# A change to a kernel

A Trainium2 kernel in Tile. Each change is traced through the code before it is run; then its result is given, and at the end why.

## The inputs

From the reference program:

~~~python
D_MODEL = 1024
BATCH = 1
SEQ = 256
DEPTH = 1
HEAD_DIM = D_MODEL // 16
GLA_HEADS = 4
GLA_DK = HEAD_DIM // 2
GLA_DV = HEAD_DIM
GLA_GATE_RANK = 16
GLA_GATE_TAU = 16.0
GLA_CHUNK = 64
CONV_CH = 4 * HEAD_DIM
CONV_GROUPS = 4
CONV_WIDTH = 31
DIFF_HEADS = 4
DIFF_D = HEAD_DIM
Q_BLOCK = 128
D_MIX = GLA_HEADS * GLA_DV + CONV_CH + DIFF_HEADS * 2 * DIFF_D
IN_SPLITS = (GLA_HEADS * GLA_DK, GLA_HEADS * GLA_DK, GLA_HEADS * GLA_DV, GLA_GATE_RANK,
             GLA_HEADS * GLA_DV, 2 * CONV_CH, DIFF_HEADS * 2 * DIFF_D,
             DIFF_HEADS * 2 * DIFF_D, DIFF_HEADS * 2 * DIFF_D)
N_IN = sum(IN_SPLITS)
N_GROUPS = 4
EXPERTS_PER_GROUP = 4
N_EXPERTS = N_GROUPS * EXPERTS_PER_GROUP
TOP_K = 2
D_EXPERT = D_MODEL // 4
EPS = 1e-6
DEPTH_2 = 2
HEAD_DIM_2 = D_MODEL // 16
NSA_HEADS = 8
NSA_KV_GROUPS = 2
FOX_HEADS = 4
MOBA_HEADS = 4
MIX_WIDTH = (NSA_HEADS + FOX_HEADS + MOBA_HEADS) * HEAD_DIM_2
ROPE_DIM = HEAD_DIM_2 // 4
ROPE_THETA = 500000.0
CMP_LEN = 32
def setup_inputs(seed=0):
    out = dict(first_inputs(seed))
    for name, value in second_inputs(seed + 1).items():
        if name != "x":
            out[name + "_2"] = value
    return out
def setup_inputs(seed=0):
    import zlib
    import numpy as np
    out = dict(_drawn_inputs(seed))
    spreads = {}
    factors = {'gla_norm_g': 5.258,
     'conv_norm_g': 5.446,
     'conv_norm_b': 8.0,
     'diff_qnorm_g': 2.752,
     'diff_knorm_g': 2.942,
     'diff_lq2': 8.0,
     'diff_subln_g': 2.906,
     'router_group_b': 6.696,
     'router_expert_b': 7.85,
     'norm_g_2': 3.64,
     'b_ada_2': 6.119,
     'fox_fbias_2': 64.0,
     'cmp_pos_2': 7.072}
    for name, (base, spread) in spreads.items():
        noise = np.random.default_rng([zlib.crc32(name.encode()), seed]).standard_normal(out[name].shape)
        drawn = base * np.exp(spread * noise) if base else spread * noise
        out[name] = __import__('jax').numpy.asarray(drawn.astype(out[name].dtype))
    for name, factor in factors.items():
        out[name] = (out[name] * factor).astype(out[name].dtype)
    return out
~~~

## The kernel

This version passes the check below. Parts that the changes do not touch are left out, as marked.

~~~python
import math
from contextlib import ExitStack
import numpy as np
import concourse.bacc as bacc
import concourse.bass as bass
import concourse.tile as tile
from concourse import mybir
F32 = mybir.dt.float32
F32R = mybir.dt.float32r
BF = mybir.dt.bfloat16
I32 = mybir.dt.int32
U8 = mybir.dt.uint8
AF = mybir.ActivationFunctionType
OP = mybir.AluOpType
AX = mybir.AxisListType
PSUM = bass.MemoryType.PSUM
P = 128
S = 256
D = 1024
NC = 8
# ... lines 21 to 26 left out
RINGS = (4, 5)
DFF = 2816
NFF = DFF // P
# ... lines 30 to 62 left out
def _constants():
# ... lines 64 to 94 left out
    comb = np.zeros((P, 32), f)
# ... lines 96 to 125 left out
_QPERM = np.concatenate([np.arange(64) + 64 * (g * 4 + r) for r in range(4) for g in range(2)])
def prepare(inp):
# ... lines 128 to 159 left out
    n2 = [c2["q"][_QPERM], np.concatenate([c2["kc"], c2["ks"], c2["kw"]]), np.concatenate([c2["mq"], c2["mk"]]),
# ... lines 161 to 185 left out
class Net:
    def __init__(self, nc, tc, ap, out, es):
        self.nc, self.tc, self.ap, self.out = nc, tc, ap, out
        self.n = 0
        self.es = es
        pool = lambda name, bufs, **k: es.enter_context(tc.tile_pool(name=name, bufs=bufs, **k))
        self.ps_pool = pool("ps", 2, space=PSUM)
        self.kp = pool("const", 1)
        self.w_es = es.enter_context(ExitStack())
        self.rings(4, 4)
        self.hl_p = pool("hl", 1)
# ... lines 197 to 200 left out
        self.m1_p = self.m1_es.enter_context(tc.tile_pool(name="m1const", bufs=1))
        self.es = es
# ... lines 203 to 210 left out
    def rings(self, raw, split):
        self.w_es.close()
        pool = lambda name, bufs: self.w_es.enter_context(self.tc.tile_pool(name=self.nm(name), bufs=bufs, side="right"))
        self.raw_p, self.hi_p, self.lo_p = pool("raw", raw), pool("hi", split), pool("lo", split)
# ... lines 215 to 217 left out
    def t(self, pool, shape, dt=F32, tag="t", bufs=None):
        k = {} if bufs is None else {"bufs": bufs}
        return pool.tile(shape, dt, tag=tag, name=self.nm(tag), **k)
    def ps(self, ring="a"):
# ... lines 222 to 224 left out
        return self.t(self.ps_pool, [P, 512], F32, "ps" + ring, bufs=1 if ring in "nm" else 2)
    def phase(self, name):
        es = ExitStack()
        mp = es.enter_context(self.tc.tile_pool(name=name, bufs=1))
        return es, lambda shape, tag, bufs=1, dt=F32: self.t(mp, shape, dt, tag, bufs)
    def w256(self):
        return self.t(self.wk, [P, 256], F32, "w256")
    def w512(self):
        return self.t(self.wk, [P, 512], F32, "w512", bufs=4)
# ... lines 234 to 246 stand in the diff
        nc = self.nc
        out = []
        n = -(-nk * wid // 1024)
        per = -(-nk // n)
        for k0 in range(0, nk, per):
            k1 = min(nk, k0 + per)
            F = (k1 - k0) * wid
            hi = self.t(self.hi_p, [P, 1024], F32R, "hi")
            lo = self.t(self.lo_p, [P, 1024], F32R, "lo")
            src = raw[:, k0 * wid:k1 * wid]
            for f in range(0, F, step):
                g = min(F, f + step)
                nc.scalar.activation(hi[:, f:g], src[:, f:g], AF.Copy)
            self.nsplit += 1
            for f in range(0, F, DSPLIT):
                g = min(F, f + DSPLIT)
                ins = nc.vector.tensor_tensor(lo[:, f:g], src[:, f:g], hi[:, f:g].bitcast(F32), OP.subtract)
                if HOLD[0] < self.nsplit <= HOLD[1]:
                    self.after(ins, self.hold)
            out.append((hi, lo, list(range(k0, k1))))
        return out
    def mm_t(self, pss, pieces, wid, M, xhl, k0, first, last, one=False):
        nc = self.nc
        for ip, (hi, lo, ks) in enumerate(pieces):
            for a, ps in enumerate(pss):
                for i, k in enumerate(ks):
                    o = wid * i + a * M
                    st = first and ip == 0 and i == 0
                    sp = last and ip == len(pieces) - 1 and i == len(ks) - 1
                    if one:
                        nc.tensor.matmul(ps[:M, 0:256], hi[:, o:o + M], xhl[:, k0 + k, 0, :], start=st, stop=False)
                        nc.tensor.matmul(ps[:M, 0:256], hi[:, o:o + M], xhl[:, k0 + k, 1, :], start=False, stop=False)
                    else:
                        nc.tensor.matmul(ps[:M, :].rearrange("p (a b) -> p a b", a=2), hi[:, o:o + M], xhl[:, k0 + k, :, :],
                                         start=st, stop=False)
                    nc.tensor.matmul(ps[:M, 0:256], lo[:, o:o + M], xhl[:, k0 + k, 0, :], start=False, stop=sp)
    def mm_n(self, pss, pieces, n, xhl, k0, first, last):
        nc = self.nc
        for ip, (hi, lo, ks) in enumerate(pieces):
            for i, k in enumerate(ks):
                st = first and ip == 0 and i == 0
                sp = last and ip == len(pieces) - 1 and i == len(ks) - 1
                wh, wl = hi[:, i * n:(i + 1) * n], lo[:, i * n:(i + 1) * n]
                for t in range(2):
                    xh = xhl[:, k0 + k, 0, t * P:(t + 1) * P]
                    xl = xhl[:, k0 + k, 1, t * P:(t + 1) * P]
                    o = pss[t][:, :n]
# ... lines 294 to 296 left out
    def pair(self, dram, hl, ring="d", one=False):
        pss = [self.ps(ring), self.ps(ring)]
        self.mm_t(pss, self.piece(dram, NC, 256), 256, P, hl, 0, True, True, one)
        return pss
    def halfB(self, ps, M=P, scale=1.0):
        tb = self.w256()
        self.nc.scalar.activation(tb[:M], ps[:M, 256:512], AF.Copy, scale=scale)
        return tb
    def put_hl(self, hl, c, h32, shift=None):
        nc = self.nc
        if shift is None:
            nc.scalar.activation(hl[:, c, 0, :], h32, AF.Copy)
            nc.vector.tensor_tensor(hl[:, c, 1, :], h32, hl[:, c, 0, :].bitcast(F32), OP.subtract)
        else:
            nc.scalar.activation(hl[:, c, 0, :], h32, AF.Identity, bias=shift)
            nc.vector.scalar_tensor_tensor(hl[:, c, 1, :], h32, shift, hl[:, c, 0, :].bitcast(F32), OP.add, OP.subtract)
    def hl(self):
        return self.t(self.hl_p, [P, NC, 2, 256], F32R, "hl")
    def cp(self, out, in_):
        self.tog ^= 1
        if self.tog:
            self.nc.scalar.activation(out, in_, AF.Copy)
        else:
            self.nc.vector.tensor_copy(out, in_)
    def setup(self):
# ... lines 322 to 328 stand in the diff
            w = slice(512 * h, 512 * (h + 1))
            nc.sync.dma_start(raw[:, w], self.ap["w1t"][0][:, w])
        self.k = {}
        self.vec = self.kp.tile([P, NVEC], F32, name="vec")
# ... lines 333 to 336 left out
    def setup_consts(self):
# ... lines 338 to 344 left out
        for n, w in (("ident", P), ("ones", P), ("tri", 2 * P)):
            nc.vector.tensor_copy(self.const(n + "b", [P, w], BF), self.k[n])
        mk = self.w256()
        nc.sync.dma_start(mk[:, :P], self.ap["k_mask"])
        nc.vector.tensor_copy(self.const("maskb", [P, 4 * P], BF).rearrange("p (a b) -> p a b", a=4),
                              mk[:, None, :P].to_broadcast([P, 4, P]))
        gm = self.const("gmask", [P, 7 * P], U8)
        for h in range(2):
            tmp = self.w512()
            w = min(512, 7 * P - 512 * h)
            nc.sync.dma_start(tmp[:, :w], self.ap["k_gmask"][:, 512 * h:512 * h + w])
            nc.vector.tensor_copy(gm[:, 512 * h:512 * h + w], tmp[:, :w])
# ... lines 357 to 360 left out
    def const(self, name, shape, dt):
        self.k[name] = (self.m1_p if name[:2] == "gm" else self.kp).tile(shape, dt, name="k_" + name)
# ... lines 363 to 368 left out
    def add_sq(self, c, tail=1):
        nc = self.nc
        sq = self.t(self.wk, [P, 256], F32, "sq", bufs=2)
# ... lines 372 to 395 left out
    def rstd(self, ps, scale, out=None):
        nc = self.nc
        r = self.w256()
        self.act(r, ps, AF.Ln, bias=self.eps, scale=scale)
        q = self.w256() if out is None else out
        self.act(q, r, AF.Exp, scale=-0.5)
        return q
    def act(self, *a, **k):
        ins = self.nc.scalar.activation(*a, **k)
        if self.tab is not None and self.tab[0] is self.nc.cur_bb:
# ... lines 406 to 412 left out
    def together(self, n, product, prev=None):
        for i in range(n):
            with ExitStack() as es:
                if i:
                    es.enter_context(self.tc.high_priority())
                ins = product(i)
            if prev is not None:
# ... lines 420 to 422 left out
    def table(self, name):
        ins = self.tc.keep_in_program_order(self.nc.scalar.preload_act_table_set(name))
        if self.tab is not None and self.tab[0] is self.nc.cur_bb:
# ... lines 426 to 428 left out
    def norm(self, gs, shift=None):
        r = self.rstd(self.nps[:, :256], 1.0 / D)
        hl = self.hl()
        self.normalize(hl, r, gs, shift)
        return hl
    def normalize(self, hl, r, gs, shift=None):
        nc = self.nc
        for c in range(NC):
# ... lines 437 to 457 stand in the diff
        t = self.small(n, f"nt{n}")
        nc.vector.tensor_scalar(y.bitcast(I32), x.bitcast(I32), -0.5, 1597463007.0, OP.mult, OP.add)
        for _ in range(4):
            nc.vector.tensor_tensor(t, y, y, OP.mult)
# ... lines 462 to 464 left out
    def log_sigmoid(self, out, L, n, T):
# ... lines 466 to 470 left out
        nc.vector.scalar_tensor_tensor(out, L, 0.0, m, OP.min, OP.subtract)
    def resid(self, ps, m, gate=None, one=False):
        nc = self.nc
        x = self.XT[:, m, :]
        g = 1.0 if gate is None else gate[:, m:m + 1]
        if not one:
            tb = self.halfB(ps, scale=g)
# ... lines 478 to 480 left out
    def out_proj(self, dram, hl, gate=None, after=None, early=None):
        for j in range(4):
            one = j == 3
            for a, ps in enumerate(self.pair(dram[j], hl, "x", one)):
                m = 2 * j + a
                self.resid(ps, m, gate, one)
                after(m) if after else self.add_sq(m, 2)
                if early:
                    early(m)
    def ff_in(self, hT, j, dram, hl):
        nc = self.nc
        one = j == NFF - 1
        pa, pb = self.pair(dram, hl, "x", one)
# ... lines 494 to 497 left out
        else:
            ta, tb = self.halfB(pa), self.halfB(pb)
            nc.vector.tensor_tensor(ta, pa[:, 0:256], ta, OP.add)
            self.act(s, ta, AF.Silu)
# ... lines 502 to 519 stand in the diff
            nc.vector.tensor_tensor(t, ps[:, 0:256], r, OP.mult)
        self.act(u, u, AF.Silu, bias=b[:, 0:1])
        nc.vector.scalar_tensor_tensor(v, v, b[:, 1:2], u, OP.add, OP.mult)
        self.put_hl(hT, 0, v)
    def ff_out(self, hT, dram, gate, after, gs=None):
        h = NFF // 2
        for m in range(NC):
            ps = self.ps("x")
            one = m == NC - 1
            for a in range(2):
                self.mm_t([ps], self.piece(dram[2 * m + a], h, P), P, P, hT, a * h, a == 0, a == 1, one)
            if one:
                self.ada_flush()
            self.resid(ps, m, gate, one)
            self.add_sq(m)
            if gs is not None:
                self.early(*gs, m)
            if not one:
                after(m)
    def first_block(self):
        nc = self.nc
        self.table("natural_log_exp_and_others")
        hl = self.hl()
        g = self.v("mix_g", 0, 8)
        for c in range(NC):
            x = self.XT[:, c, :]
            nc.scalar.activation(hl[:, c, 0, :], x, AF.Copy, scale=g[:, c:c + 1])
            nc.vector.scalar_tensor_tensor(hl[:, c, 1, :], x, g[:, c:c + 1], hl[:, c, 0, :].bitcast(F32), OP.mult, OP.subtract)
        self.mark("norm1")
        self.ada_pool(2)
        es, T = self.phase("mix1")
        mix = self.mixer1(hl, T)
        self.table("natural_log_exp_and_others")
        es.close()
        self.m1_es.close()
        self.mark("ada0")
        self.ada(ADA1[0])
        self.mark("out1")
        self.ada_pool(4)
        es, T = self.phase("moe0")
        moe = Moe(self, T)
        self.out_proj(self.ap["w1o"], mix, after=moe.token_rows)
        self.mark("ada0")
        self.ada(ADA1[1])
        self.ada_pool()
# ... lines 565 to 574 stand in the diff
        for c in range(NC):
            sq = ssum if c == 0 else self.t(self.wk, [P, 256], F32, "sq", bufs=2)
            nc.scalar.activation(sq, self.XT[:, c, :], AF.Square)
            if c:
                nc.vector.tensor_tensor(ssum, ssum, sq, OP.add)
        ps = self.ps("n")
# ... lines 581 to 585 left out
        self.act(r, ps[:, 0:258], AF.Ln, bias=self.eps, scale=1.0 / D)
        self.act(r, r, AF.Exp, scale=-0.5)
        return r[:, 0:256], r[:, 256:258]
    def mixer1(self, hl, T):
        nc = self.nc
        first = self.pair(self.ap["w1t"][0], hl)
# ... lines 592 to 595 left out
        def evac(u, ps, sc=1.0):
            tb = self.halfB(ps, scale=sc)
            nc.vector.scalar_tensor_tensor(u, ps[:, 0:256], sc, tb, OP.mult, OP.add)
            nc.vector.tensor_tensor(u, u, r, OP.mult)
        def scaled(out, ps, t):
            self.tog ^= 1
            if self.tog:
                nc.scalar.activation(out, ps, AF.Copy, scale=rn[:, t:t + 1])
# ... lines 604 to 606 left out
        for a, ps in enumerate(first):
# ... lines 608 to 610 left out
        for a, ps in enumerate(self.pair(self.ap["w1t"][1], hl)):
            th = self.w256()
            evac(th, ps)
            self.act(th, th, AF.Tanh, scale=0.5)
            nc.vector.scalar_tensor_tensor(zp[:, a, 30:], th, 1.0, av[a], OP.add, OP.mult)
        sog = []
        for a, ps in enumerate(self.pair(self.ap["w1t"][3], hl)):
# ... lines 618 to 639 left out
        for a, ps in enumerate(self.pair(self.ap["w1t"][2], hl)):
# ... lines 641 to 688 left out
        mix = self.hl()
# ... lines 690 to 773 left out
    def diff1(self, T, ss, nat, dv):
# ... lines 775 to 780 left out
        for i in range(2):
# ... lines 782 to 786 left out
            for hp in range(2):
# ... lines 788 to 792 left out
                nc.scalar.activation(z[:, 2 * hp:2 * hp + 2, :].rearrange("p a b -> p (a b)"), pt, AF.Copy,
                                     scale=(gq if i == 0 else self.v("kg")))
# ... lines 795 to 813 left out
        for hp in range(2):
# ... lines 815 to 822 left out
            for m in range(2):
                p0, p1 = pms[m]
                self.mask_pair(p0, p1)
                n0, n1 = self.neg_max(p0, p1)
# ... lines 827 to 852 left out
    def neg_max(self, p0, p1):
        nc = self.nc
        n0, n1 = self.small(2, "n0"), self.small(2, "n1")
# ... lines 856 to 902 left out
    def ada_setup(self):
# ... lines 904 to 908 left out
        self.mod = [self.kp.tile([P, 72], F32, name=f"mod{l}") for l in range(2)]
        self.gs = [self.kp.tile([P, 24], F32, name=f"gs{l}") for l in range(2)]
    def ada_pool(self, bufs=0):
        self.ar_es.close()
        if bufs:
            self.ar_p = self.ar_es.enter_context(self.tc.tile_pool(name=self.nm("adaraw"), bufs=bufs, side="right"))
    def ada(self, n, acc=None):
# ... lines 916 to 928 left out
    def ada_flush(self, stop=False):
        if self.ada_sum is not None:
            acc, nj = self.ada_sum
            self.ada_mm(self.k["ones"][:, 0:32], acc, nj, stop)
            self.ada_sum = None
    def ada_step(self, l, b, c, acc):
# ... lines 935 to 942 left out
        raw = self.ada_raw[:, o:o + 512 * nj]
# ... lines 944 to 946 left out
        else:
            for j in range(0, 512 * nj, ADW):
                w = slice(j, j + ADW)
                if self.ada_sum is None:
                    nc.vector.tensor_scalar(acc[:, w], raw[:, w], self.cact[:, c, 0:1], None, OP.mult)
                else:
                    nc.vector.scalar_tensor_tensor(acc[:, w], raw[:, w], self.cact[:, c, 0:1], acc[:, w], OP.mult, OP.add)
            self.ada_sum = acc, nj
# ... lines 955 to 957 left out
        acc, self.ada_acc = self.ada_acc, None
        row = self.t(self.wk, [P, 512], F32, "adarow", bufs=1)
        nc.scalar.activation(row[:, :P * nj], acc[:, :P * nj], AF.Copy)
# ... lines 961 to 964 left out
        dst = self.mod[l][:, 16 * b:16 * b + 4 * nj].rearrange("p (j s) -> p j s", j=4)
        bias = self.v("b_ada", 72 * l + 16 * b, 4 * nj).rearrange("p (j s) -> p j s", j=4)
        nc.vector.tensor_tensor(dst, src, bias, OP.add)
        m = self.mod[l]
        if b in (0, 2, 3):
            o, s = ((8, 0), None, (32, 1), (56, 2))[b]
            nc.vector.scalar_tensor_tensor(self.gs[l][:, 8 * s:8 * s + 8], m[:, o:o + 8], 1.0,
# ... lines 972 to 975 left out
    def layer(self, l):
        m = self.mod[l]
        sub = lambda s: (self.gs[l][:, 8 * s:8 * s + 8], m[:, 24 * s:24 * s + 8])
        gate = lambda s: m[:, 24 * s + 16:24 * s + 24]
        n = ADA[l]
        self.ffn(l, 0, sub(0), gate(0), n[0], n[1], n[2])
        self.mark(f"norm2{l}")
        assert self.ada_at >= 40 * l + 24
        hl = self.norm(*sub(1))
        self.ada(n[3])
        es, T = self.phase(f"mix2{l}")
        self.mark(f"mix2{l}")
        mix = self.mixer2(l, hl, T)
        es.close()
        self.mark(f"ada{l}")
        self.ada(n[4])
# ... lines 992 to 998 stand in the diff
        hT = T([P, NFF, 2, 256], "hT", 1, F32R)
        return es, hT, T([P, 2048], "acc") if n and self.ada_at < 80 else None
# ... lines 1001 to 1016 stand in the diff
            self.ada((j + 1) * n1 // NFF - j * n1 // NFF, acc)
        self.table("natural_log_exp_and_others")
        assert self.ada_at >= (40 * l + 16, 48 if l == 0 else 80)[f]
        self.mark(f"ffo{l}{f}")
        self.ff_out(hT, self.ap[f"w2_{l}{f}"], gate, lambda m: self.ada((m + 1) * n2 // 7 - m * n2 // 7, acc), nxt)
        es.close()
    def rope(self, Q, nh, t):
        nc = self.nc
        t1 = self.t(self.wk, [P, 8, 16], F32, "rp1", bufs=2)
        t2 = self.t(self.wk, [P, 8, 16], F32, "rp2", bufs=2)
        cs = self.cos[:, t, None, :].to_broadcast([P, nh, 16])
        nc.vector.tensor_tensor(t1[:, :nh], Q[:, :, 0:16], cs, OP.mult)
        for a in range(2):
            sn = self.sin[:, t, None, 8 * a:8 * a + 8].to_broadcast([P, nh, 8])
            nc.vector.tensor_tensor(t2[:, :nh, 8 * a:8 * a + 8], Q[:, :, 8 - 8 * a:16 - 8 * a], sn, OP.mult)
        nc.vector.tensor_tensor(Q[:, :, 0:16], t1[:, :nh], t2[:, :nh], OP.add)
    def nat(self, dram, n, hl):
        pq = [self.ps("d"), self.ps("d")]
        for j in range(2):
            self.mm_n(pq, self.piece(dram[j], 4, n), n, hl, 4 * j, j == 0, j == 1)
# ... lines 1037 to 1046 left out
    def mixer2(self, l, hl, T):
# ... lines 1048 to 1053 left out
        for t in range(2):
            nc.scalar.activation(kn[:, t, :], pk[t][:, :384], AF.Copy)
# ... lines 1056 to 1064 left out
        for g in range(2):
# ... lines 1066 to 1070 left out
            hi, lo = (k[:, g].rearrange("p a b -> p (a b)") for k in kT)
# ... lines 1072 to 1099 left out
        self.act(sg, sg, AF.Exp, scale=-1.0)
# ... lines 1101 to 1134 left out
        for t in range(2):
            nc.scalar.activation(mn[:, t, 0:256], pq[t][:, 0:256], AF.Copy, scale=0.125)
            nc.vector.tensor_copy(mn[:, t, 256:512], pq[t][:, 256:512])
            self.rope(mn[:, t, :].rearrange("p (h d) -> p h d", h=8), 8, t)
        mix = self.hl()
        for t in range(2):
            sl = slice(t * P, (t + 1) * P)
            pv_ = po[t].rearrange("p (r q) -> p r q", r=4)
            nc.scalar.activation(mix[:, 0:4, 0, sl], pv_, AF.Copy)
            nc.vector.tensor_tensor(mix[:, 0:4, 1, sl], pv_, mix[:, 0:4, 0, sl].bitcast(F32), OP.subtract)
        self.mark(f"fox{l}")
        self.causal(T, mix, 4, fT[:, 0], fT[:, 1], 0, v2, 0, NB)
        mT = T([P, 8, 256], "qT")[:, 0:4]
        self.heads_t(mn, mT, "a")
        self.causal(T, mix, 6, mT, mT, 2, v2, 256, None)
        return mix
    def compressed(self, l, T, kn, vn, qT, sg, po):
        nc, ap, ident = self.nc, self.ap, self.k["ident"]
        Zc = [T([P, 16, 32], "apT", 3) for i in range(2)]
        for i, src in enumerate((kn, vn)):
            du = self.w512().rearrange("p (t g a d) -> p t g a d", t=2, g=2, a=2)
# ... lines 1156 to 1167 left out
                for a in range(2):
                    r = slice(64 * a, 64 * a + 64)
                    for e in range(2):
                        self.cp(Zc[i][r, 8 * e:8 * e + 8, 16 * g:16 * g + 15], tv[r, a, :, e:e + 15])
# ... lines 1172 to 1179 stand in the diff
                        raw[:, 256 * (k + q):256 * (k + q) + 256], start=(j == k == 0), stop=(j == 1 and k == 4),
                        tile_position=(0, 32 * q)))
        w2 = T([P, 2, 2, 64], "cw2")
        nc.sync.dma_start(w2, ap[f"cw2_{l}"].rearrange("p (a b c) -> p a b c", a=2, b=2))
        H = self.w512()
        nc.scalar.activation(H, pc, AF.Copy)
        ph = self.ps("n")
        for m in range(4):
            nc.tensor.matmul(ph[:, 32 * m:32 * m + 32], H[:, m * P:(m + 1) * P], self.k["comb"], start=True, stop=True)
        hx, hu, ht = self.w256()[:, 0:P], T([P, P], "hu"), T([P, 4, 32], "ht")
        htf = ht.rearrange("p a b -> p (a b)")
        nc.vector.tensor_copy(hx, ph[:, 0:P])
# ... lines 1192 to 1195 left out
        self.act(hu, hu, AF.Exp, scale=-2.0 * math.sqrt(2.0 / math.pi))
# ... lines 1197 to 1206 left out
        nc.scalar.activation(KB[:, :, 0, :], kv, AF.Copy)
        nc.vector.tensor_tensor(KB[:, :, 1, :], kv, KB[:, :, 0, :].bitcast(F32), OP.subtract)
        hr = self.w256().rearrange("p (m a b) -> p m a b", m=2, a=4)
        for m in range(2):
            nc.vector.tensor_copy(hr[:, m], ht[:, 2 + m, None, :].to_broadcast([P, 4, 32]))
# ... lines 1212 to 1216 left out
        VB = self.w512().rearrange("p (h d) -> p h d", h=8)
        nc.vector.tensor_tensor(VB, vr[:, None, :].to_broadcast([P, 8, 64]),
                                self.k["vbm"][:, :, None].to_broadcast([P, 8, 64]), OP.mult)
# ... lines 1220 to 1228 left out
            nc.vector.tensor_tensor(SC[:, t], pv[:, :, 1], self.k["cmask"][:, None, 16 * t:16 * t + 16].to_broadcast([P, 8, 16]),
                                    OP.add)
# ... lines 1231 to 1255 left out
    def selected(self, T, kT, vn, qT, sg, po):
        nc, ident, mb = self.nc, self.k["ident"], self.k["maskb"]
        sgg = sg.rearrange("p t (g r b) -> p t g r b", g=2, r=4)
        for rp in range(2):
            su = T([P, 2, 2, 2, 2], "su", 2)
            P0, P1 = [], []
            for g in range(2):
# ... lines 1263 to 1278 left out
                for e in range(2):
# ... lines 1280 to 1285 left out
                    n1 = self.small(2, "an1")
# ... lines 1287 to 1311 left out
    def causal(self, T, mix, c0, qT, kT, ko, v, vo, NB):
# ... lines 1313 to 1323 left out
        for hb in range(2):
# ... lines 1325 to 1331 left out
            n0, n1 = self.neg_max(p0, p1)
            w1s = T([P, 2, 256], "aP1", 6)
            for e in range(2):
# ... lines 1335 to 1337 left out
                self.act(w1, p1[:, e * 256:e * 256 + 256], AF.Exp, bias=n1[:, e:e + 1], accum_out=su[:, h, 1:2])
# ... lines 1339 to 1341 left out
        for e in range(2):
# ... lines 1343 to 1354 left out
            self.put_hl(mix, c0 + e, po[:, 0:256])
    def final(self):
# ... lines 1357 to 1359 left out
        for c in range(NC):
            nc.scalar.activation(self.XT[:, c, :], self.XT[:, c, :], AF.Copy, scale=g[:, c:c + 1])
        ov = self.out.rearrange("p (c s) -> p c s", c=NC)
        c = 0
        for n in (1, 1, 2, 2, 2):
            x = self.XT[:, c:c + n]
            nc.vector.tensor_tensor(x, x, r[:, None, :].to_broadcast([P, n, 256]), OP.mult)
            nc.sync.dma_start(ov[:, c:c + n], x)
            c += n
# ... lines 1369 to 1382 stand in the diff
        self.final()
class Moe:
    def __init__(self, net, T):
        self.net, self.T, self.T0 = net, T, T
# ... lines 1387 to 1396 left out
        nc.vector.tensor_tensor(rw, rw, net.v("ffn_g", 0, 8)[:, :, None].to_broadcast([P, NC, 20]), OP.mult)
# ... lines 1398 to 1400 left out
    def token_rows(self, m):
        net, nc = self.net, self.net.nc
        if m % 2 == 0:
            self.pt = net.ps("e")
        for t in range(2):
            x = net.XT[:, m, t * P:(t + 1) * P]
# ... lines 1407 to 1410 left out
        if m % 2:
# ... lines 1412 to 1416 left out
            h = net.w512().rearrange("p (t d) -> p t d", t=2)
            nc.vector.tensor_tensor(h, pt, self.grep[:, None, sl].to_broadcast([P, 2, 256]), OP.mult)
            nc.scalar.activation(self.hh[:, :, sl], h, AF.Copy)
            nc.vector.tensor_tensor(self.hw[:, :, sl], h, self.hh[:, :, sl].bitcast(F32), OP.subtract)
    def route(self):
        net, nc, T = self.net, self.net.nc, self.T0
# ... lines 1423 to 1428 left out
        net.act(ss, ss, AF.Ln, bias=net.eps, scale=1.0 / D)
        self.ep = s(5)
        self.rs = self.ep[:, :, 4]
        net.act(self.rs, ss, AF.Exp, scale=-0.5)
# ... lines 1433 to 1486 left out
        cho = s(4, 4, dt=BF)
        V.tensor_tensor(cho, goh[:, :, :, None].to_broadcast([P, 2, 4, 4]), o1[:, :, None, :].to_broadcast([P, 2, 4, 4]), OP.mult)
# ... lines 1489 to 1497 left out
        V.tensor_tensor(rk, kf[:, None, :].to_broadcast([P, 2, 4]), B(gk), OP.is_equal)
# ... lines 1499 to 1503 left out
        V.scalar_tensor_tensor(sl, o1, -4096.0, place, OP.mult, OP.subtract)
        self.slot = s(4, 4)
        V.tensor_tensor(self.slot, rk[:, :, :, None].to_broadcast([P, 2, 4, 4]), sl[:, :, None, :].to_broadcast([P, 2, 4, 4]), OP.mult)
        V.scalar_tensor_tensor(self.experts.rearrange("p (r e) -> p r e", r=4), qf[:, :, None].to_broadcast([P, 4, 4]), 4.0,
                               gi[:, None, 0:4].to_broadcast([P, 4, 4]), OP.mult, OP.add)
        ov = T([P, 4, 4], "ov")
        V.tensor_tensor(ov, pk[:, 32:48].rearrange("p (g e) -> p g e", g=4), big[:, :, None].to_broadcast([P, 4, 4]), OP.subtract)
# ... lines 1511 to 1520 left out
    TILES = [(0, (e,)) for e in range(4)] + [(r, (2 * q, 2 * q + 1)) for r in range(1, 4) for q in range(2)]
    WORK = (0, 4, 1, 5, 2, 6, 3, 7, 8, 9)
    def weights(self, r, e, j):
        if j == 2:
            return self.net.ap["edn"][bass.ds(self.order[r] * 4 + e, 1)].rearrange("a p n -> (a p) n")
        return self.net.ap["egu"][bass.ds(self.order[r] * 8 + (2 * e + j), 1)].rearrange("a p n -> (a p) n")
# ... lines 1527 to 1533 stand in the diff
        self.net.nc.vector.tensor_scalar(out, self.iota[:, :n], slot[:, t, r, e:e + 1], None, OP.is_equal)
    def slot_gates(self, lhsT, tiles):
        net, nc = self.net, self.net.nc
        n = len(tiles)
        ps = net.ps("n")
# ... lines 1539 to 1541 left out
        gs = self.T([P, n, 2], f"gs{n}")
        pv = ps[:, 0:5 * n].rearrange("p (n c) -> p n c", c=5)
        nc.vector.tensor_copy(gs[:, :, 1], pv[:, :, 4])
        for g, (r, es) in enumerate(tiles):
            for h, e in enumerate(es):
                p = slice(64 * h, 64 * h + P // len(es))
                nc.vector.tensor_tensor(gs[p, g, 0:1], pv[p, g, e:e + 1], gs[p, g, 1:2], OP.mult)
        return gs
    def split_in(self, e, xh, xl):
        net, nc = self.net, self.net.nc
        pg = net.ps("d")
        for j in range(2):
            for hi, lo, ks in net.piece(self.weights(0, e, j), 4, 512):
                for i, k in enumerate(ks):
                    c = 4 * j + k
                    wh, wl = hi[:, 512 * i:512 * i + 512], lo[:, 512 * i:512 * i + 512]
# ... lines 1558 to 1561 left out
    def hidden(self, pg, gs):
        net, nc = self.net, self.net.nc
        s, hd = net.w256(), net.w256()
        net.act(s, pg[:, 0:256], AF.Silu, scale=gs[:, 1:2])
        nc.vector.scalar_tensor_tensor(hd, s, gs[:, 0:1], pg[:, 256:512], OP.mult, OP.mult)
# ... lines 1567 to 1570 left out
    def split_out(self, e, pg, gs):
        net, nc = self.net, self.net.nc
        pt = self.hidden(pg, gs)
        hT = self.T([P, 2, 256], "ehT", 2, F32R)
        nc.scalar.activation(hT[:, 0, :], pt[:, 0:256], AF.Copy)
        nc.vector.tensor_tensor(hT[:, 1, :], pt[:, 0:256], hT[:, 0, :].bitcast(F32), OP.subtract)
        y = [net.ps("e"), net.ps("e")]
        for hi, lo, ks in net.piece(self.weights(0, e, 2), 2, 1024):
# ... lines 1579 to 1594 left out
    def whole_in(self, r, es, x, raws=None):
        pg = self.net.ps("d")
        for j in range(2):
            raw = [self.raw(r, e, j) if raws is None else raws(h, r, e, j) for h, e in enumerate(es)]
# ... lines 1599 to 1602 left out
    def whole_out(self, r, es, pg, gs, raws=None):
        net, nc = self.net, self.net.nc
        pt = self.hidden(pg, gs)
        hT = self.T([P, 256], "ehf", 2)
        nc.scalar.activation(hT, pt[:, 0:256], AF.Copy)
        y = [net.ps("e"), net.ps("e")]
        raw = [self.raw(r, e, 2) if raws is None else raws(h, r, e, 2) for h, e in enumerate(es)]
# ... lines 1610 to 1614 left out
    def rows_out(self, y, yo):
        nc = self.net.nc
        for b in range(2):
            yv = y[b].rearrange("p (a s) -> p a s", a=2)
            hi, lo = yo[:, 0, 2 * b:2 * b + 2], yo[:, 1, 2 * b:2 * b + 2]
# ... lines 1620 to 1623 left out
        net, nc = self.net, self.net.nc
# ... lines 1625 to 1630 left out
    def scatter(self, y, PT, rings, after=None):
        net, nc = self.net, self.net.nc
        pss = [net.ps(r) for r in rings]
        n = len(rings)
        for m0 in range(0, 4, n):
            if m0:
                pss = [net.ps(r) for r in rings]
# ... lines 1638 to 1648 left out
    def run(self):
        net, nc, T = self.net, self.net.nc, self.T
# ... lines 1651 to 1663 left out
        xs = (net.t(net.hl_p, [P, NC, 512], F32R, "hl"), T([P, NC, 512], "xl", 1, F32R))
        for c in range(NC):
            for src, dst in zip((hh, hw), xs):
# ... lines 1667 to 1669 left out
                if c % 2 or dst is xs[0]:
                    nc.scalar.activation(dst[:, c, :], pg, AF.Copy)
                else:
                    nc.vector.tensor_copy(dst[:, c, :], pg)
        for t in range(2):
            nc.vector.tensor_tensor(Pm[:, t, 512:].rearrange("p (c n) -> p c n", n=64),
                                    self.iota[:, None, :64].to_broadcast([P, 12, 64]),
                                    self.slot[:, t, 1:4].rearrange("p r e -> p (r e)")[:, :, None].to_broadcast([P, 12, 64]),
                                    OP.is_equal)
        gs = self.slot_gates(lambda t, g: Pm[:, t, g * P:(g + 1) * P].bitcast(F32), self.TILES)
        net.table("silu_and_others")
        def gathered(r):
            x = net.t(net.hl_p, [P, NC, 512], F32, "hl")[:, :, 0:256] if r == 3 else T([P, NC, 256], "xp")
            o = 256 * (r + 1)
            for c in range(NC):
                pg = net.ps("x")
                for i, src in enumerate((hh, hw)):
                    for t in range(2):
                        nc.tensor.matmul(pg[:, :256], src[:, t, c * P:(c + 1) * P], Pm[:, t, o:o + 256],
                                         start=(i == t == 0), stop=(i == t == 1))
                net.cp(x[:, c, :], pg[:, :256])
            return x
        net.mark("moe")
# ... lines 1693 to 1699 stand in the diff
        for i in range(n + 2):
            if i < n:
                g = self.WORK[i]
                r, es = self.TILES[g]
# ... lines 1704 to 1708 left out
                else:
                    o = (g % 2) * P
                    pgs[g] = self.whole_in(r, es, lambda c: x[r][:, c, o:o + P])
# ... lines 1712 to 1718 left out
            if 1 <= i <= n:
                g = self.WORK[i - 1]
                r, es = self.TILES[g]
                y = self.whole_out(r, es, pgs.pop(g), gs[:, g]) if r else self.split_out(g, pgs.pop(g), gs[:, g])
                ys[g] = self.rows_out(y, yos[i % 2])
    def further(self):
        net, nc, T = self.net, self.net.nc, self.T
        raw = net.t(net.hl_p, [P, 2, 2048], F32, "hl")
# ... lines 1727 to 1730 left out
        nc.vector.tensor_copy(epx.rearrange("p t (r e) c -> p t r e c", r=4)[:, :, :, :, 0],
                              self.ep[:, :, None, 0:4].to_broadcast([P, 2, 4, 4]))
        nc.vector.tensor_copy(epx[:, :, :, 1], self.ep[:, :, 4:5].to_broadcast([P, 2, 16]))
        with net.tc.For_i(0, 16) as i:
# ... lines 1735 to 1744 left out
            gs = T([P, 2], "gsx")
# ... lines 1746 to 1778 left out
~~~

## The check

Each version is built for the chip and then run in the instruction-level simulator with its race detector on. The run must end, and the outputs must be finite and agree with the reference within bounds. A version can fail by a data race, a semaphore race, a deadlock, NaN or inf, wrong values, a read of memory that it has not written, or a refusal by the build. The simulator fills memory that was never written with NaN and refuses most reads of bytes that still belong to an earlier tile. Tile gives a tile its slot at its first write; tiles of one tag take their slots in the order in which the code first writes them, while other ready work may be reordered; a deadlock over slots is found when the kernel is built.

## Change 1, to the kernel above

~~~diff
--- before.py
+++ after.py
@@ -234,13 +234,15 @@
     def small(self, n, tag=None):
         tag = tag or f"s{n}"
         return self.t(self.sm, [P, n], F32, tag)
+    def raw(self):
+        return self.t(self.raw_p, [P, NC * 258], F32, "raw")
     def piece(self, dram, nk, wid, raw=None):
         nc = self.nc
         if raw is None and self.loaded:
             raw, step = self.loaded.pop(0)
             return self.split(raw, nk, wid, step)
         if raw is None:
-            raw = self.t(self.raw_p, [P, 2048], F32, "raw")
+            raw = self.raw()
         nc.sync.dma_start(raw[:, :nk * wid], dram)
         return self.split(raw, nk, wid)
     def split(self, raw, nk, wid, step=1024):
@@ -322,7 +324,7 @@
         nc = self.nc
         self.XT = self.x_p.tile([P, NC, S], F32, name="XT")
         xs = self.ap["xT"].rearrange("p (c s) -> p c s", c=NC)
-        raw = self.t(self.raw_p, [P, 2048], F32, "raw")
+        raw = self.raw()
         self.loaded.append((raw, 512))
         for h in range(4):
             nc.sync.dma_start(self.XT[:, 2 * h:2 * h + 2], xs[:, 2 * h:2 * h + 2])
@@ -437,21 +439,16 @@
             h = self.w256()
             nc.vector.scalar_tensor_tensor(h, self.XT[:, c, :], gs[:, c:c + 1], r, OP.mult, OP.mult)
             self.put_hl(hl, c, h, None if shift is None else shift[:, c:c + 1])
-    def early(self, gs, shift, m, hT=None):
+    def early(self, gs, shift, m, dve=False):
         nc = self.nc
         if m == 0:
-            if hT is None:
-                self.ehl = self.t(self.hl_p, [P, NC, 2, 258], F32R, "hl")
-            else:
-                self.ehl = hT.rearrange("p a b c -> p (a b c)")[:, -NC * 516:].rearrange("p (a b c) -> p a b c", a=NC, b=2)
-            hi = self.ehl[:, :, 0, 256:258]
-            sh = shift[:, :, None].to_broadcast([P, NC, 2])
-            nc.scalar.activation(hi, sh, AF.Copy)
-            nc.vector.tensor_tensor(self.ehl[:, :, 1, 256:258], sh, hi.bitcast(F32), OP.subtract)
-        x, g = self.XT[:, m, :], gs[:, m:m + 1]
-        hi, lo = (self.ehl[:, m, i, 0:256] for i in range(2))
-        nc.scalar.activation(hi, x, AF.Copy, scale=g)
-        nc.vector.scalar_tensor_tensor(lo, x, g, hi.bitcast(F32), OP.mult, OP.subtract)
+            self.xg = self.raw()[:, 0:NC * 258].rearrange("p (a c) -> p a c", a=NC)
+            nc.vector.tensor_copy(self.xg[:, :, 256:258], shift[:, :, None].to_broadcast([P, NC, 2]))
+        out, x, g = self.xg[:, m, 0:256], self.XT[:, m, :], gs[:, m:m + 1]
+        if dve:
+            nc.vector.tensor_scalar(out, x, g, None, OP.mult)
+        else:
+            nc.scalar.activation(out, x, AF.Copy, scale=g)
     def newton(self, x, n):
         nc = self.nc
         y = self.small(n, f"ny{n}")
@@ -502,18 +499,18 @@
             nc.vector.tensor_tensor(tb, pb[:, 0:256], tb, OP.add)
             nc.vector.tensor_tensor(s, s, tb, OP.mult)
         self.put_hl(hT, j, s)
-    def ff_early(self, hT, dram, r, norm):
+    def ff_early(self, dram):
         nc = self.nc
         pss = [self.ps("x"), self.ps("x")]
-        pieces = self.piece(dram, NC, 256)
-        for ip, (hi, lo, ks) in enumerate(pieces):
+        raw = self.raw()
+        nc.sync.dma_start(raw[:, 0:2048], dram)
+        for k in range(NC):
             for a, ps in enumerate(pss):
-                for i, k in enumerate(ks):
-                    o = 256 * i + a * P
-                    for j, (w, x) in enumerate(((hi, 0), (hi, 1), (lo, 0))):
-                        nc.tensor.matmul(ps[:, 0:258], w[:, o:o + P], self.ehl[:, k, x, :], start=(ip == i == j == 0),
-                                         stop=(ip == len(pieces) - 1 and i == len(ks) - 1 and j == 2))
-        norm()
+                o = 256 * k + a * P
+                nc.tensor.matmul(ps[:, 0:258], raw[:, o:o + P], self.xg[:, k, :], start=(k == 0), stop=(k == NC - 1))
+        return pss
+    def ff_joined(self, hT, pss, r):
+        nc = self.nc
         u, v, b = self.w256(), self.w256(), self.small(2, "ffb")
         for a, (t, ps) in enumerate(zip((u, v), pss)):
             nc.vector.tensor_copy(b[:, a:a + 1], ps[:, 256:257])
@@ -565,10 +562,22 @@
         self.rings(6, 3)
         es2, moe.T = self.phase("moe1")
         moe.run()
-        es2.close()
-        es.close()
-        self.rings(*RINGS)
-        self.ada_pool(2)
+        def end():
+            es2.close()
+            es.close()
+            self.rings(*RINGS)
+            self.ada_pool(2)
+            self.second_consts()
+        self.moe_end = end
+    def second_consts(self):
+        m2 = self.es.enter_context(self.tc.tile_pool(name="m2const", bufs=1))
+        tmp = self.w512()
+        self.nc.sync.dma_start(tmp, self.ap["k_sel"])
+        self.k["selb"] = m2.tile([P, 512], BF, name="k_selb")
+        self.nc.vector.tensor_copy(self.k["selb"], tmp)
+        for n in ("cmask", "comb", "vbm"):
+            self.k[n] = m2.tile(list(self.ap["k_" + n].shape), F32, name="k_" + n)
+            self.nc.sync.dma_start(self.k[n], self.ap["k_" + n])
     def first_rstd(self, T):
         nc = self.nc
         ssum = self.t(self.wk, [P, 256], F32, "ssum", bufs=1)
@@ -992,7 +1001,7 @@
         assert self.ada_at >= 40 * l + 32
         ph = self.ffn_phase(l, 1, n[6] + n[7])
         self.mark(f"out2{l}")
-        self.out_proj(self.ap[f"w2o_{l}"], mix, gate(1), early=lambda m: self.early(*sub(2), m, ph[1]))
+        self.out_proj(self.ap[f"w2o_{l}"], mix, gate(1), early=lambda m: self.early(*sub(2), m))
         self.ffn(l, 1, sub(2), gate(2), n[5], n[6], n[7], ph, None if l else (self.gs[1][:, 0:8], self.mod[1][:, 0:8]))
     def ffn_phase(self, l, f, n):
         es, T = self.phase(f"ffn{l}{f}")
@@ -1001,16 +1010,16 @@
     def ffn(self, l, f, sub, gate, n0, n1, n2, ph=None, nxt=None):
         self.mark(f"ffi{l}{f}")
         assert self.ada_at >= 40 * l + (8, 32)[f]
+        first = self.ff_early(self.ap[f"w13_{l}{f}"][0])
         r = self.rstd(self.nps[:, :256], 1.0 / D)
+        if l == f == 0:
+            self.moe_end()
         self.ada(n0)
-        if ph is None:
-            ph = self.ffn_phase(l, f, n1 + n2)
-            hl = self.ehl[:, :, :, 0:256]
-        else:
-            hl = self.hl()
-        es, hT, acc = ph
+        es, hT, acc = ph or self.ffn_phase(l, f, n1 + n2)
+        hl = self.hl()
         self.table("silu_and_others")
-        self.ff_early(hT, self.ap[f"w13_{l}{f}"][0], r, lambda: self.normalize(hl, r, *sub))
+        self.normalize(hl, r, *sub)
+        self.ff_joined(hT, first, r)
         for j in range(NFF):
             if j:
                 self.ff_in(hT, j, self.ap[f"w13_{l}{f}"][j], hl)
@@ -1172,8 +1181,8 @@
         pc = self.ps("n")
         for i in range(2):
             for j in range(2):
-                raw = self.t(self.raw_p, [P, 2048], F32, "raw")
-                nc.sync.dma_start(raw, ap[f"cw1_{l}"][2 * i + j])
+                raw = self.raw()
+                nc.sync.dma_start(raw[:, 0:2048], ap[f"cw1_{l}"][2 * i + j])
                 for k in (0, 4):
                     self.together(4, lambda q: nc.tensor.matmul(
                         pc[32 * q:32 * q + 32, 256 * i:256 * i + 256], Zc[i][:, 8 * j + k + q, :],
@@ -1369,14 +1378,6 @@
     def run(self):
         self.setup()
         self.first_block()
-        m2 = self.es.enter_context(self.tc.tile_pool(name="m2const", bufs=1))
-        tmp = self.w512()
-        self.nc.sync.dma_start(tmp, self.ap["k_sel"])
-        self.k["selb"] = m2.tile([P, 512], BF, name="k_selb")
-        self.nc.vector.tensor_copy(self.k["selb"], tmp)
-        for n in ("cmask", "comb", "vbm"):
-            self.k[n] = m2.tile(list(self.ap["k_" + n].shape), F32, name="k_" + n)
-            self.nc.sync.dma_start(self.k[n], self.ap["k_" + n])
         for l in range(2):
             self.layer(l)
         self.ada_pool()
@@ -1527,7 +1528,7 @@
     def raw(self, r, e, j):
         if (r, e, j) in self.loaded:
             return self.loaded.pop((r, e, j))
-        raw = self.net.t(self.net.raw_p, [P, 2048], F32, "raw")
+        raw = self.net.raw()[:, 0:2048]
         self.net.nc.sync.dma_start(raw, self.weights(r, e, j))
         return raw
     def slots(self, t, r, e, n, slot, out):
@@ -1693,7 +1694,7 @@
         def after(m):
             net.sum_sq(m)
             for e in range(2):
-                net.early(net.gs[0][:, 0:8], net.mod[0][:, 0:8], m + e)
+                net.early(net.gs[0][:, 0:8], net.mod[0][:, 0:8], m + e, True)
         n = len(self.WORK)
         x, yos = {}, [self.T0([P, 2, 4, 256], "m8", 4, F32R) for _ in range(2)]
         pgs, ys = {}, {}
~~~

### Trace

Step 1. Hunks in order.
- `Net.raw()` is new: a `[P, NC * 258]` = `[P, 2064]` F32 tile in `raw_p`, tag `raw`. `piece` and `setup` now call it.
- `early` no longer fills a hi/lo `ehl` (in `hl_p`, or in the tail of `hT`). It fills `self.xg`, one F32 `raw` tile viewed `[P, 8, 258]`, on ScalarE or, with `dve`, on VectorE.
- `ff_early` takes a raw weight tile and issues F32 matmuls into two `x` banks, then returns them. `ff_joined` does the evacuation.
- `first_block` stores a closure `end` that closes the MoE phases, rebuilds the rings and calls `second_consts` (moved from `run`).
- `layer` drops the `ph[1]` argument.
- `ffn` runs `ff_early` first, then `rstd`, `moe_end` (l = f = 0), `ada(n0)`, the phase, `hl`, `normalize`, `ff_joined`.
- `compressed` and `Moe.raw` slice the wider tile. The MoE `after` passes `True`.

Step 2. Shapes of the raw tile. `piece` writes `raw[:, :nk * wid]`; its largest width is 8 * 256 = 2048, and `ff_out` uses 11 * 128 = 1408. `split` reads `raw[:, k0 * wid:k1 * wid]`, inside the written part. `setup` writes `512*h` to `512*(h+1)` for h = 0..3, so up to 2048. In `compressed` the DMA fills 0:2048, and the last read is 256 * 7 + 256 = 2048. `Moe.raw` returns columns 0:2048, all written by its DMA. Columns 2048 to 2063 hold data only in `xg`, so no never-written column is read.

Step 3. Is `xg` fully written before its first read? At m = 0 the `tensor_copy` writes columns 256:258 for all eight chunks from `shift[:, :, None]` broadcast to `[P, 8, 2]`. Then chunk m receives 0:256, for m = 0..7. `out_proj` runs j = 0..3 and a = 0, 1, giving m = 0, 1, ..., 7. `ff_out` calls `self.early(*gs, m)` for all eight. The MoE `after(m)` writes m and m + 1; its calling lines in `scatter` are left out, but the same chunk set had to be complete for the removed `ehl`. `ff_early` reads `self.xg[:, k, :]` for k = 0..7, 258 columns each, all of them covered.

Step 4. Does the m = 0 write still see finished modulation values? `early` reads `gs` and `shift` at the same places as before, and `layer` keeps `assert self.ada_at >= 40 * l + 32` before `out_proj`. The moved reads of `self.nps` and of `gs` in `normalize` come later than the writers, so no value is read early.

Step 5. Can a long-held `xg` deadlock the `raw` tag? Under `RINGS` there are 4 slots. In `ff_out` of layer 0, `xg` is first written at m = 0, after two pieces. It stays live through pieces 2..15 and the next `ff_early`. If slots rotated rigidly, the fourth later tile would need the slot of `xg`, whose last reader lies further on. Slots are however taken from a pool of free ones at first write, and the other three return as their splits finish. A middle trip, m = 4, loads two pieces through those three. The last needer, `raw = self.raw()` in `ff_early`, also takes one of the three. In `out_proj` three more raws follow `xg` before `ff_early`. In the MoE there are 6 slots; `xg` begins in `after`, at the scatter. Weights prefetched in unseen lines are popped by `Moe.raw`. No wait cycle appears.

Step 6. PSUM slots. `pss = [self.ps("x"), self.ps("x")]` takes two `x` banks, now held across `rstd`, `moe_end`, `ada(n0)` and `normalize`. Does any of these ask for `x`? `rstd` reads `nps`; `normalize` and `second_consts` take no bank. The ring used inside `ada` is left out. The printed use `self.ada_acc` persists over calls between `ff_in` trips, and each trip needs two `x` banks, so that accumulator is likely not in `x`. Whether the short transfer at lines 961-964 uses `x` is not printed; nothing shown makes it so. The first `ff_in` comes after `ff_joined`, which frees the banks.

Step 7. The matmuls. For k = 0, a = 0: `raw[:, 0:128]` and `xg[:, 0, :]`, `start=True`. For k = 0, a = 1: `raw[:, 128:256]` into the other bank. For k = 7, a = 1: o = 1920, ending at 2048, `stop=True`. Both operands are F32 in SBUF with K = 128; the output is 258 F32 = 1032 bytes, inside a 2 KiB bank. The Trainium skill's PSUM page says a first matmul clears the written bits of its whole bank. Each group has its own bank, so neither start disturbs the other. F32 matmuls of this form already occur in `compressed` and in `gathered`.

Step 8. Values. Previously hi*hi + hi*lo + lo*hi approximated W·(x g). One F32 product now gives the same sum, with at least that precision. Column 256 gives W·shift. `ff_joined` copies it to `b[:, a:a + 1]` and multiplies columns 0:256 by `r`, giving r·W(xg) + W·shift, the normalised input times W. The algebra is unchanged. `u`, `v` and `b` are made in `ff_joined`, and `r` is passed in.

Step 9. Is `r` kept alive? It comes from `w256` in `wk`, before `ada(n0)` and `normalize`. The latter takes eight `w256` tiles while `r` lives, as it did inside `norm()`. `u` and `v` again come after them, so the order of these tiles is the former one. `second_consts` adds one `w512` tile (4 slots), read once by a copy and then free.

Step 10. Pool order at `moe_end`. On the right side the ada pool is closed (`self.ada_pool()` came before `rings(6, 3)`), so only the rings are there. On the left, moe0 and then moe1 are open. Between `moe.run()` and `end()` the code runs `mark`, `ff_early` and `rstd`; the printed ones open no pool. `end` closes es2, then es, then `rings` closes and reopens the ring pools. `xg` and the weight tile were in the old rings, and their readers are recorded before the close. Later pools on those bytes depend on their release. Then `m2const` opens on `self.es`, before `ffn_phase`, so the stack order holds. `ada(n0)` finds `ada_pool(2)` open, and `selb`, `cmask`, `comb` and `vbm` are first used in `mixer2`, later.

Step 11. `hl = self.hl()` with one slot. In `ffn(0,0)` the earlier holders are MoE tiles, finished by the scatter. In `ffn(1,0)` the holder is the former ffn's `hl`, last read in `ff_in` j = 21. In f = 1 it is `mix`, last read in `out_proj`. None is read again, so the slot comes free.

Step 12. Space. Each raw slot grows 64 bytes: 384 at 6 slots, 256 at 4. The `hl` tag falls from 8*2*258*4 = 16512 to 16384 bytes, so net growth is 256 in the MoE and 128 elsewhere. The whole total cannot be formed from the printed code.

Step 13. Engine rules. `tensor_scalar(out, x, g, None, OP.mult)` is SBUF F32 with a `[P, 1]` scalar. The ScalarE form has the `scale=g` use already present. `nsplit` now counts fewer splits, which moves the `HOLD` window only if it lies past the first `ffn`; its bounds are left out. The hold adds an ordering edge to an earlier instruction, not a value.

Step 14. Weighing. No printed line gives a fault. The riskiest new access is the read of `xg` and its weight tile from rings that `moe_end` then closes; it is closed by `first = self.ff_early(...)` standing before `self.moe_end()`, with the release ordered after its readers. Small doubts remain over 256 bytes of space and over the `x` banks held across `ada(n0)`. The forecast is a pass.

Verdict before the run: it passes the check (chance of passing: 84 in 100).

### Result

The version passed the check. It also gave the right result on a Trainium2 chip.

## Why change 1 passed

A near version was refused by the build:

~~~text
ValueError: Not enough space for pool "moe1" with 33.5625 kb per partition, max_allocated=0 in MemoryType.SB. There was 28.4375 kb per partition left
  Pool allocated at kernel.py:228
  line 1763, in kernel: build(nc, tc, ap, out)
  line 1753, in build: with ExitStack() as es:
~~~

From that version to this one (the hunks that bear on the fault; 7 others are left out):

~~~diff
--- before.py
+++ after.py
@@ -235,4 +235,6 @@
         tag = tag or f"s{n}"
         return self.t(self.sm, [P, n], F32, tag)
+    def raw(self):
+        return self.t(self.raw_p, [P, NC * 258], F32, "raw")
     def piece(self, dram, nk, wid, raw=None):
         nc = self.nc
@@ -438,10 +440,14 @@
             nc.vector.scalar_tensor_tensor(h, self.XT[:, c, :], gs[:, c:c + 1], r, OP.mult, OP.mult)
             self.put_hl(hl, c, h, None if shift is None else shift[:, c:c + 1])
-    def early(self, gs, shift, m):
+    def early(self, gs, shift, m, dve=False):
         nc = self.nc
         if m == 0:
-            self.xg = self.t(self.xg_p, [P, NC, 258], F32, "xg")
+            self.xg = self.raw()[:, 0:NC * 258].rearrange("p (a c) -> p a c", a=NC)
             nc.vector.tensor_copy(self.xg[:, :, 256:258], shift[:, :, None].to_broadcast([P, NC, 2]))
-        nc.scalar.activation(self.xg[:, m, 0:256], self.XT[:, m, :], AF.Copy, scale=gs[:, m:m + 1])
+        out, x, g = self.xg[:, m, 0:256], self.XT[:, m, :], gs[:, m:m + 1]
+        if dve:
+            nc.vector.tensor_scalar(out, x, g, None, OP.mult)
+        else:
+            nc.scalar.activation(out, x, AF.Copy, scale=g)
     def newton(self, x, n):
         nc = self.nc
@@ -542,5 +550,4 @@
         es.close()
         self.m1_es.close()
-        self.xg_p = self.es.enter_context(self.tc.tile_pool(name="xg", bufs=1))
         self.mark("ada0")
         self.ada(ADA1[0])
@@ -556,8 +563,20 @@
         es2, moe.T = self.phase("moe1")
         moe.run()
-        es2.close()
-        es.close()
-        self.rings(*RINGS)
-        self.ada_pool(2)
+        def end():
+            es2.close()
+            es.close()
+            self.rings(*RINGS)
+            self.ada_pool(2)
+            self.second_consts()
+        self.moe_end = end
+    def second_consts(self):
+        m2 = self.es.enter_context(self.tc.tile_pool(name="m2const", bufs=1))
+        tmp = self.w512()
+        self.nc.sync.dma_start(tmp, self.ap["k_sel"])
+        self.k["selb"] = m2.tile([P, 512], BF, name="k_selb")
+        self.nc.vector.tensor_copy(self.k["selb"], tmp)
+        for n in ("cmask", "comb", "vbm"):
+            self.k[n] = m2.tile(list(self.ap["k_" + n].shape), F32, name="k_" + n)
+            self.nc.sync.dma_start(self.k[n], self.ap["k_" + n])
     def first_rstd(self, T):
         nc = self.nc
@@ -992,12 +1011,14 @@
         self.mark(f"ffi{l}{f}")
         assert self.ada_at >= 40 * l + (8, 32)[f]
+        first = self.ff_early(self.ap[f"w13_{l}{f}"][0])
         r = self.rstd(self.nps[:, :256], 1.0 / D)
+        if l == f == 0:
+            self.moe_end()
         self.ada(n0)
-        if ph is None:
-            ph = self.ffn_phase(l, f, n1 + n2)
+        es, hT, acc = ph or self.ffn_phase(l, f, n1 + n2)
         hl = self.hl()
-        es, hT, acc = ph
         self.table("silu_and_others")
-        self.ff_early(hT, self.ap[f"w13_{l}{f}"][0], r, lambda: self.normalize(hl, r, *sub))
+        self.normalize(hl, r, *sub)
+        self.ff_joined(hT, first, r)
         for j in range(NFF):
             if j:
~~~

The product's input needs 2064 columns: `NC * 258` F32 is 8256 bytes per partition. It must live from the MoE scatter to the first FFN product. In the near version that span crossed the rebuilding of the pools; here the product is issued before it.

The near version gave it a pool of its own, `self.xg_p = ...tile_pool(name="xg", bufs=1)`, opened before the MoE phases. The build then found 28.4375 kb left for `moe1`, which wants 33.5625: short by 5.125 kb. The message does not name `xg`, but its 8.0625 kb exceeds the shortfall.

Here `self.xg = self.raw()[:, 0:NC * 258]` borrows a ring slot. Each slot grows by 64 bytes, so six cost 0.375 kb. Without padding, 28.4375 + 8.0625 - 0.375 = 36.125 kb, which leaves 2.5625 kb.

The loan brings a second risk: `self.rings(*RINGS)` discards the old ring. `first = self.ff_early(...)` stands before `self.moe_end()`, so the products that read `xg` are issued before the pools close. The two `x` banks carry the result to `ff_joined`. These rules come from the message and the code. The opposite order was not run.

The trace in hindsight. The forecast was right. Step 10 decided lifetime, step 3 coverage and step 5 the slots. Step 7 has one false part: "F32 matmuls of this form already occur in `compressed` and in `gathered`". `compressed` holds; in `gathered` the operand `Pm[:, t, o:o + 256]` is not bitcast, while `slot_gates` must write `.bitcast(F32)` on the same tile, so it is not F32 there. Step 12 recounts: 384 - 128 = 256 and 256 - 128 = 128 bytes; it could not form the total, and the near message now gives about 2.5625 kb spare, unpadded. Steps 3, 6, 12 and 13 leaned on left-out lines: the calls of `after`, the bank in `ada`, the total and `HOLD`. The run settles all four for this build.

To carry over. When a tile that must outlive a phase moves into a borrowed ring slot, check that every reader is issued before the ring pool is closed. Add up the bytes of each slot of the widened tag against those of a separate pool.
